# Transformer block with differential attention and a routed mixture of experts

A Trainium2 kernel in raw Bass, and a series of changes to it. Each change is traced through the code, then its result is given.

The kernel gives each engine its own instruction stream and orders the streams with explicit semaphores; one PSUM tensor, `ps`, is shared as eight banks of 512 floats. Attention runs as 24 units (six heads by four query tiles) in which PE, ACT, DVE and Pool work on neighbouring units at once. Routing then sends each of 512 tokens to 8 of 64 experts: Pool, DVE and PE build a table of 128-row blocks, from which come the token numbers in `slots` and, together with `bend`, the per-block codes in `steer`, while the shared expert runs between these steps. The expert loop gathers token rows into `xg`, transposes and multiplies them with weights held in four lanes, and scatters the results to `y_dram`. At the end SP loads those rows back in eight chunks through heap slots for the final reduction.

## The inputs

The reference program's inputs, by name, type and shape:

~~~text
x: float32 [1, 512, 1024]
c: float32 [1, 1024]
ctx: float32 [1, 256, 1024]
c_ctx: float32 [1024]
w_mod: float32 [1, 1024, 6144]
b_mod: float32 [1, 6144]
g_attn_pre: float32 [1, 1024]
g_attn_post: float32 [1, 1024]
w_in: float32 [1, 1024, 2560]
w_fourier: float32 [1, 4, 64, 64]
lambda_q1: float32 [1, 64]
lambda_k1: float32 [1, 64]
lambda_q2: float32 [1, 64]
lambda_k2: float32 [1, 64]
g_subln: float32 [1, 128]
w_out: float32 [1, 1024, 1024]
g_ffn_pre: float32 [1, 1024]
g_ffn_post: float32 [1, 1024]
w_router: float32 [1, 1024, 64]
router_bias: float32 [1, 64]
w_gate: float32 [1, 64, 1024, 256]
w_up: float32 [1, 64, 1024, 256]
w_down: float32 [1, 64, 256, 1024]
ws_gate: float32 [1, 1024, 256]
ws_up: float32 [1, 1024, 256]
ws_down: float32 [1, 256, 1024]
~~~

## The kernel

This version passes the check below. Parts that the changes do not touch are left out, as marked.

~~~python
import math
from contextlib import ExitStack
import concourse.bass as bass
from concourse import mybir
F32 = mybir.dt.float32
I32 = mybir.dt.int32
U32 = mybir.dt.uint32
ALU = mybir.AluOpType
ACT = mybir.ActivationFunctionType
AX = mybir.AxisListType.X
P = 128
D = 1024
KC = D // P
NLAT, NCTX = 512, 256
NT = NLAT // P
NCT = NCTX // P
NTOK = NLAT + NCTX
FW = 256
HEADS, HD = 6, 64
VD = 2 * HD
QKW = HEADS * VD
NE, TOPK, NGRP, TOPG = 64, 8, 8, 4
GE = NE // NGRP
DE = 256
MIXC = (FW + QKW) // P
EPS = 1e-6
LAM0 = 0.8 - 0.6 * math.exp(-0.3 * 0)
ROUTED_SCALE = 2.5
UNITS = HEADS * NT
U = 4
MAXOV = NLAT * TOPK // P - 1
TURNS = NE // U + MAXOV
SPAN, SPANS = 6, 8
assert SPAN * SPANS >= TURNS - 1
NB = (TURNS + 1) * U
SKIP = 100000.0
GU_W = KC * DE
WBUF = 3 * GU_W
FRONT = 8 * 512
NFRONT = 5
RBUFS = 7
C_ID, C_TRI, C_IOTA, C_LT, C_V, C_CC, C_SC = 0, 128, 256, 448, 512, 544, 672
C_MAP = 800
C_ROW = 802
C_ALL = 803
def at(index, size):
    return slice(index, index + size) if isinstance(index, int) else bass.ds(index, size)
def need(eng, sem, value):
    if not (isinstance(value, int) and value <= 0):
        eng.wait_ge(sem, value)
def build(nc, A):
    ctx = ExitStack()
    sb = lambda name, shape, dt=F32: ctx.enter_context(nc.sbuf_tensor(name, shape, dt))
    sem = lambda name: ctx.enter_context(nc.semaphore(name))
    with ctx:
# ... lines 56 to 59 left out
        sreg = sb("sreg", [P, 3072])
        freg = sb("freg", [P, 2560])
        grow = sb("grow", [P, 2, D])
        const = sb("const", [P, C_ALL])
        ones = sb("ones", [P, P])
        stat = sb("stat", [P, 4, 16])
# ... lines 66 to 76 left out
        rbias = sb("rbias", [P, NE])
        take = sb("take", [P, U], I32)
        put = sb("put", [P, U, 4], I32)
        ps = ctx.enter_context(nc.psum_tensor("ps", [P, 8, 512], F32))
        psf = ps[:].rearrange("p b n -> p (b n)")
        h2_dram = nc.dram_tensor("h2_rows", [NLAT, D], F32, kind="Internal").ap()
        y_dram = nc.dram_tensor("y_rows", [NLAT * TOPK, D], F32, kind="Internal").ap()
# ... lines 84 to 97 left out
        rt = qreg[:, 4096:6144]
        gsum, rank, idxf, skf, wkf, pf, bf = (rt[:, 1792 + 32 * i:1824 + 32 * i] for i in range(7))
        slots = rt[:, 0:5 * NB].bitcast(I32).rearrange("p (b k) -> p b k", k=5)
        steer = rt[0:1, 1408:1408 + NB + 3].bitcast(I32)
        table = rt[:, 1024:1024 + 2 * NB]
        prob = sreg[:].rearrange("p (s m n) -> p s m n", s=2, m=2)
        xctx = sreg[:, 0:2048].rearrange("p (t n) -> p t n", t=NCT)
        ropeA = sreg[:, 0:1024].rearrange("p (s n) -> p s n", s=2)
        ropeB = sreg[:, 1024:2048].rearrange("p (s n) -> p s n", s=2)
        srow = sreg[:, 0:2048].rearrange("p (s n) -> p s n", s=2)
        xgT = sreg[:, 0:2048].rearrange("p (s c n) -> p s c n", s=2, c=KC)
        hmid = sreg[:, 2048:2560].rearrange("p (s n) -> p s n", s=2)
        hmT = sreg[:, 2560:3072].rearrange("p (s c n) -> p s c n", s=2, c=2)
        lamv = sreg[:, 2048:2304].rearrange("p (i d) -> p i d", i=4)
        wbd = sreg[:, 2304:2560].rearrange("p (j n) -> p j n", j=2)
        bd = sreg[:, 2560:3072].rearrange("p (j s n) -> p j s n", j=2, s=2)
        ropet = freg[:, 1024:1536].rearrange("p (t s d) -> p t s d", t=NT, s=2)
        qz = freg[:, 0:512].rearrange("p (s m n) -> p s m n", s=2, m=2)
        onrm = freg[:, 512:768].rearrange("p (s n) -> p s n", s=2)
        junk = freg[:, 768:896]
        silc = grow[:, 1, 0:256].rearrange("p (c s) -> p c s", c=KC)
        osb = grow[:, 1, 256:512].rearrange("p (s n) -> p s n", s=2)
        FT = freg[:, 0:1024].rearrange("p (j n) -> p j n", j=2)
        aT = freg[:, 1024:2560].rearrange("p (s n) -> p s n", s=2)
        sq = freg[:, 1024:2048]
        yb = freg[:, 0:2048].rearrange("p (s n) -> p s n", s=2)
        gsil = freg[:, 2048:2560].rearrange("p (s n) -> p s n", s=2)
        ident = const[:, C_ID:C_ID + P]
        tri = const[:, C_TRI:C_TRI + P]
        iota = const[:, C_IOTA:C_IOTA + NB]
        cond_in, const_in, small_in, late_in = sem("cond_in"), sem("const_in"), sem("small_in"), sem("late_in")
        wbd_zero, wbd_in = sem("wbd_zero"), sem("wbd_in")
        x_in = [sem(f"x_in{t}") for t in range(NCT + NT)]
        item_in = [sem(f"item_in{s}") for s in range(NFRONT)]
        dve_step, pool_step = sem("dve_step"), sem("pool_step")
        setup = sem("setup")
        silc_ready, lam_sum, lam_exp = sem("silc_ready"), sem("lam_sum"), sem("lam_exp")
        squares, rms_ready, xn_ready = sem("squares"), sem("rms_ready"), sem("xn_ready")
        bd_done, bd_ready = sem("bd_done"), sem("bd_ready")
# ... lines 137 to 149 left out
        pv_done, o_copied, o_square, o_rms, o_normed = sem("pv_done"), sem("o_copied"), sem("o_square"), sem("o_rms"), sem("o_normed")
        ot_done, ot_out = sem("ot_done"), sem("ot_out")
        rowc_ready, row_done = sem("rowc_ready"), sem("row_done")
        row_out = [sem("row_out_act"), sem("row_out_dve")]
        pool_tick = sem("pool_tick")
        wo_done, y_square, y_rms, y_scaled, x1_ready = (sem(n) for n in ("wo_done", "y_square", "y_rms", "y_scaled", "x1_ready"))
        x1_square, x1_rms, h_scaled, h2_ready = (sem(n) for n in ("x1_square", "x1_rms", "h_scaled", "h2_ready"))
        h2_stored = [sem("h2_stored0"), sem("h2_stored1")]
        h2t_done, h2t_act, h2t_dve = sem("h2t_done"), sem("h2t_act"), sem("h2t_dve")
        logits_done, scores_ready, mask_ready, pos_done = sem("logits_done"), sem("scores_ready"), sem("mask_ready"), sem("pos_done")
        place_ready, places, table_copied, table_spread, xg_zero = (
            sem(n) for n in ("place_ready", "places", "table_copied", "table_spread", "xg_zero"))
        hot_ready, hot_used, slots_ready, steer_ready = sem("hot_ready"), sem("hot_used"), sem("slots_ready"), sem("steer_ready")
        sgu_done, s_gate, s_up, s_mid, smt_done, smt_out, sy_done, sy_out = (
            sem(n) for n in ("sgu_done", "s_gate", "s_up", "s_mid", "smt_done", "smt_out", "sy_done", "sy_out"))
        w_in = [sem(f"w_in{s}") for s in range(U)]
        take_ready, put_ready = sem("take_ready"), sem("put_ready")
        xg_in = [sem("xg_in0"), sem("xg_in1")]
        gu_done, gate_ready, mid_ready = sem("gu_done"), sem("gate_ready"), sem("mid_ready")
        mt_done, mt_out = sem("mt_done"), sem("mt_out")
        xt_done, xt_act, xt_dve = sem("xt_done"), sem("xt_act"), sem("xt_dve")
        dn_done, y_act, y_dve = sem("dn_done"), sem("y_act"), sem("y_dve")
        y_out = [sem("y_out0"), sem("y_out1")]
        moe_done = sem("moe_done")
        r_in = [sem(f"r_in{c}") for c in range(2 * NT)]
# ... lines 175 to 177 left out
        CHUNK_TILES = [range(2, 6), range(2, 6), range(6), range(6), range(6)]
# ... lines 179 to 187 left out
        def item(name):
            s = place[name] % NFRONT
            return ring[:, s * FRONT:(s + 1) * FRONT]
        def item_landed(eng, name):
            i = place[name]
            eng.wait_ge(item_in[i % NFRONT], 16 * (i // NFRONT + 1))
# ... lines 194 to 213 left out
        def landed_shared(eng):
            i = place["shgu"]
            eng.wait_ge(item_in[i % NFRONT], 16 * (i // NFRONT + 2))
        def wbuf(s):
            k = 1 + (s + 2) % U
            return heap[:, k * WBUF:(k + 1) * WBUF]
        def gate_up(buf):
            return buf[:, 0:2 * GU_W].rearrange("p (w c n) -> p w c n", w=2, c=KC)
        def down(buf):
            return buf[:, 2 * GU_W:].rearrange("p (c n) -> p c n", c=2)
        def done_scatters(g, u):
            k = (u - 3) // 2 + 1 if (u - 1) % 2 == 0 else (u - 4) // 2 + 1
            return g * (32 * U // 2) + 32 * k
        def ranks(c):
            k = 1 + c % RBUFS
            return heap[:, k * 4096:(k + 1) * 4096].rearrange("p (k n) -> p k n", k=TOPK)
# ... lines 230 to 232 left out
        def halves(bank):
            return ps[:, bank].rearrange("p (a w n) -> p a w n", a=2, w=2)
        def hot(t):
            area = (qreg[:, WBUF:], hreg[:, 0:TOPK * (P + 2 * NB)])[t % 2]
            ph = area[:, 0:TOPK * P].rearrange("p (k n) -> p k n", k=TOPK)
            bvw = area[:, TOPK * P:TOPK * (P + 2 * NB)].rearrange("p (k n) -> p k n", k=TOPK)
            return ph, bvw
# ... lines 240 to 276 left out
                    def pool_step_(e, c=c, width=width, slot=slot, n=n_rope):
                        e.wait_ge(roped, n)
                        lo = FW if c == 0 else 0
                        a, b = ropeA[:, slot, lo:width], ropeB[:, slot, lo:width]
                        e.tensor_tensor(a, a, b, ALU.add).then_inc(rope_sum, 1)
# ... lines 282 to 323 left out
        NSMALL, NLATE = 6, 7
        block = ctx.enter_context(nc.Block())
        @block.sync
        def _(sp):
            col = lambda a: a.rearrange("(p c) -> p c", c=KC)
            sp.dma_start(colc[:, 0], col(A["c"][0])).then_inc(cond_in, 16)
            sp.dma_start(colc[:, 1], col(A["c_ctx"])).then_inc(cond_in, 16)
            sp.dma_start(const[:], A["consts"]).then_inc(const_in, 16)
            xl = A["x"][0].rearrange("(t p) n -> t p n", p=P)
            xc = A["ctx"][0].rearrange("(t p) n -> t p n", p=P)
# ... lines 334 to 348 left out
            def load_expert(s, e):
                v = gate_up(wbuf(s))
                sp.dma_start(v[:, 0], A["w_gate"][0, e].rearrange("(p c) n -> p c n", c=KC)).then_inc(w_in[s], 16)
                sp.dma_start(v[:, 1], A["w_up"][0, e].rearrange("(p c) n -> p c n", c=KC)).then_inc(w_in[s], 16)
                sp.dma_start(down(wbuf(s)), A["w_down"][0, e].rearrange("(c p) n -> p c n", c=2)).then_inc(w_in[s], 16)
# ... lines 354 to 382 left out
            for c in range(2 * NT):
                if c >= RBUFS:
                    sp.wait_ge(r_red, c - RBUFS + 1)
                sp.dma_start(ranks(c), yv[c // 2, c % 2]).then_inc(r_in[c], 16)
            for t in range(NT):
# ... lines 388 to 394 left out
        def _(act):
# ... lines 396 to 438 left out
            def exps(n, h, qt):
                need(act, at_done, n - 1)
                for m in range(2):
                    act.wait_ge(nmax[m], n + 1)
                    act.activation(prob[:, qt % 2, m], psf[:, 1024 * m:1024 * m + NTOK], ACT.Exp,
                                   bias=stat[:, qt, m:m + 1], accum_out=stat[:, qt, 2 + m:3 + m]).then_inc(exped[m], 1)
            def at_evac(n, qt):
                act.wait_ge(at_done, n + 1)
                act.activation(aT[:, qt % 2, 0:512], ps[:, 4], ACT.Copy).then_inc(at_out[0], 1)
            def square(n, qt):
                act.wait_ge(pv_done, n + 1)
                act.wait_ge(combined, n + 1)
                act.activation(osb[:, qt % 2], ps[:, 6, 0:VD], ACT.Copy, scale=stat[:, qt, 4:5]).then_inc(o_copied, 1)
                act.wait_ge(o_copied, n + 1)
                act.activation(junk, osb[:, qt % 2], ACT.Square, accum_out=stat[:, qt, 7:8]).then_inc(o_square, 1)
            def ot_evac(n, h, qt):
                act.wait_ge(ot_done, n + 1)
                act.activation(mixT[:, at((2 + h) * NLAT + qt * P, P)], ps[:, 7, 0:P], ACT.Copy,
                               scale=gsub[:, 1:2]).then_inc(ot_out, 1)
# ... lines 458 to 487 left out
            def h2t_evac(t):
                act.wait_ge(h2t_done, t + 1)
                act.activation(hT2[:, 0:4, t * P:(t + 1) * P], ps[:, 4].rearrange("p (c n) -> p c n", c=4), ACT.Copy)\
                    .then_inc(h2t_act, 1)
# ... lines 492 to 506 left out
            def shared_gate(t):
                act.wait_ge(sgu_done, t + 1)
                if t >= 2:
                    act.wait_ge(s_mid, t - 1)
                act.activation(gsil[:, t % 2], ps[:, t % 2, 0:DE], ACT.Silu).then_inc(s_gate, 1)
                act.activation(sreg[:, 1024 + (t % 2) * DE:1024 + (t % 2) * DE + DE], ps[:, t % 2, DE:2 * DE], ACT.Copy)\
                   .then_inc(s_up, 1)
            def shared_out(t):
                act.wait_ge(smt_done, t + 1)
                act.activation(hmT[:, t % 2], ps[:, 6, 0:256].rearrange("p (c n) -> p c n", c=2), ACT.Copy)\
                   .then_inc(smt_out, 1)
            def shared_y(t):
                act.wait_ge(sy_done, t + 1)
                act.activation(shy[:, t], psf[:, 1024:2048], ACT.Copy).then_inc(sy_out, 1)
# ... lines 521 to 527 left out
            def x_evac(n, s):
                act.wait_ge(xt_done, n + 1)
                act.activation(xgT[:, s, 0:4], ps[:, 4].rearrange("p (c n) -> p c n", c=4), ACT.Copy)\
                   .then_inc(xt_act, 1)
            def mid_evac(n, s):
                act.wait_ge(mt_done, n + 1)
                act.activation(hmT[:, s], ps[:, 6, 0:256].rearrange("p (c n) -> p c n", c=2), ACT.Copy)\
                   .then_inc(mt_out, 1)
            def y_evac(b, u):
                act.wait_ge(put_ready, b + 1)
                act.wait_ge(dn_done, b + 1)
                w = put[:, u, 2:3].bitcast(F32)
                act.activation(yb[:, u % 2, 0:512], ps[:, 2], ACT.Copy, scale=w).then_inc(y_act, 1)
# ... lines 541 to 552 left out
            def act_ending(g):
                mid_evac(g * U - 1, 1)
                act.wait_ge(y_out[1], done_scatters(g, 0))
                y_evac(g * U - 1, U - 1)
# ... lines 557 to 577 left out
        def _(pe):
            mm = nc.tensor.matmul
            def modulation(m):
                item_landed(pe, f"mod{m}0")
                if m >= 2:
                    pe.wait_ge(mod_ready, m - 1 if m < 4 else m)
                w = [item(f"mod{m}{h}").rearrange("p (k n) -> p k n", k=4) for h in range(2)]
                for k in range(KC):
# ... lines 586 to 647 left out
            pe.wait_ge(*plan_proj["free"][-1])
            pe.wait_ge(roped, sum(1 for s, _ in plan_proj["free"] if s is roped))
            pe.wait_ge(turn_out, n_turn)
            pe.wait_ge(bd_ready, 1)
# ... lines 652 to 667 left out
            def scores(n, h, qt, m):
                if m == 0:
                    pe.wait_ge(q_staged, n + 1)
                need(pe, exped[m], n)
                mm(ps[:, 2 * m], qz[:, qt % 2, m], kT[:, at(h * NTOK, 512)], start=True, stop=True)
                mm(ps[:, 2 * m + 1, 0:256], qz[:, qt % 2, m], kT[:, at(h * NTOK + 512, 256)],
                   start=True, stop=True).then_inc(s_done[m], 1)
            def values(n, h, qt):
                pe.wait_ge(at_out[0], n + 1)
                pe.wait_ge(at_out[1], n + 1)
                need(pe, o_copied, n)
                for k in range(NCT + NT):
                    last = mm(ps[:, 6, 0:VD], aT[:, qt % 2, k * P:(k + 1) * P], vt[:, k, at(h * VD, VD)],
                              start=(k == 0), stop=(k == NCT + NT - 1))
                last.then_inc(pv_done, 1)
# ... lines 683 to 690 left out
            def turn_out_rows(n, qt):
                pe.wait_ge(o_normed, n + 1)
                need(pe, ot_out, n)
                nc.tensor.transpose(ps[:, 7, 0:P], onrm[:, qt % 2], ident).then_inc(ot_done, 1)
# ... lines 695 to 720 left out
            turn_out_rows(UNITS - 1, 3)
            pe.wait_ge(o_copied, UNITS)
            modulation(4)
            pe.wait_ge(ot_out, UNITS)
            modulation(5)
            pe.wait_ge(rowc_ready, 1)
            for i in range(8):
# ... lines 728 to 734 left out
                last.then_inc(row_done, 1)
            pe.wait_ge(ot_out, UNITS)
            item_landed(pe, "wo0")
            w = [item(f"wo{n}").rearrange("p (c n) -> p c n", c=MIXC) for n in range(2)]
# ... lines 739 to 775 left out
            def shared_gu(t):
                pe.wait_ge(*((s_up, t - 1) if t >= 2 else (y_scaled, NT)))
                for k in range(KC):
                    last = mm(ps[:, t % 2], hT2[:, k, t * P:(t + 1) * P], gu[:, :, k], start=(k == 0), stop=(k == KC - 1))
                last.then_inc(sgu_done, 1)
            def shared_down(t):
                pe.wait_ge(s_mid, t + 1)
                if t:
                    pe.wait_ge(smt_out, t)
                v = hmid[:, t % 2].rearrange("p (j c) -> p j c", c=2)
                for c in range(2):
                    last = nc.tensor.transpose(ps[:, 6, c * P:(c + 1) * P], v[:, :, c], ident)
                last.then_inc(smt_done, 1)
                pe.wait_ge(smt_out, t + 1)
                if t:
                    pe.wait_ge(sy_out, t)
                for n in range(2):
                    for c in range(2):
                        last = mm(ps[:, 2 + n], hmT[:, t % 2, c], dn[:, c, n * 512:(n + 1) * 512],
                                  start=(c == 0), stop=(c == 1))
                last.then_inc(sy_done, 1)
# ... lines 797 to 800 left out
            for t in range(NT):
                mm(ps[:, 4, t * NE:(t + 1) * NE], tri, mask[:, t], start=True, stop=(t == 0))
                for s in range(t):
                    mm(ps[:, 4, t * NE:(t + 1) * NE], ones[:], mask[:, s], start=False, stop=(s == t - 1))
            for t in range(NT):
                last = mm(ps[:, 5, 0:NE], ones[:], mask[:, t], start=(t == 0), stop=(t == NT - 1))
            last.then_inc(pos_done, 1)
            shared_gu(2)
# ... lines 809 to 811 left out
            for t in range(NT):
                pe.wait_ge(hot_ready, t + 1)
                pe.wait_ge(places, t + 1)
                ph, bvw = hot(t)
                for k in range(TOPK):
                    last = mm(ps[:, 7, 0:2 * NB], ph[:, k], bvw[:, k], start=(t == 0 and k == 0),
                              stop=(t == NT - 1 and k == TOPK - 1))
                last.then_inc(hot_used, 1)
            shared_down(2)
            pe.wait_ge(table_copied, 1)
            for a in range(2):
                for n in range(2):
                    mm(ps[64 * n:64 * n + 64, 4 + a, 0:2 * NB], ident[:, 64 * a:64 * a + 64], table,
                       start=True, stop=True)
            mm(ps[0:1, 0, 0:NB], const[:, C_MAP + 1:C_MAP + 2], table[:, 0:NB], start=True, stop=True)
            for u in range(U):
                last = mm(ps[0:1, 0, NB + u * (NB // U):NB + (u + 1) * (NB // U)], freg[:, 224 + u:225 + u],
                          ident[:, 0:NB // U], start=True, stop=True)
            last.then_inc(table_spread, 1)
            shared_down(3)
            def turn_x(n, s, k):
                pe.wait_ge(xg_in[s], 16 * (k + 1))
                for c in range(KC):
                    last = nc.tensor.transpose(ps[:, 4 + c // 4, (c % 4) * P:(c % 4 + 1) * P],
                                               xg[:, s].rearrange("p (j c) -> p j c", c=KC)[:, :, c], ident)
                last.then_inc(xt_done, 1)
            def pe_block(g, u):
                b = g * U + u
                first = isinstance(g, int) and b == 0
                code = pe.value_load(steer[0:1, at(u * (NB // U) + g, 1)], min_val=0, max_val=2 * (NE // U) - 1)
                if not first:
                    before = pe.value_load(steer[0:1, code_before(g, u)], min_val=0, max_val=2 * (NE // U) - 1)
                pe.wait_ge(w_in[u], 48 + 48 * (code >> 1))
                pe.wait_ge(xt_act, b + 1)
                pe.wait_ge(xt_dve, b + 1)
                need(pe, mid_ready, b - 1)
                gu = gate_up(wbuf(u))
                def gate_up_half(a):
                    for k in range(KC):
                        for f in range(2):
                            last = mm(halves(u % 2)[64 * f:64 * f + 64, a], xgT[:, u % 2, k, 64 * a:64 * a + 64],
                                      gu[:, :, k, P * f:P * f + P], start=(k == 0), stop=(k == KC - 1))
                    return last
                with pe.If((code & 1) > 0):
                    gate_up_half(1)
                gate_up_half(0).then_inc(gu_done, 1)
# ... lines 858 to 862 left out
            def code_before(g, u):
                return at((u - 1) % U * (NB // U) + (g if u else g - 1), 1)
            def mid_turn(b, u):
                pe.wait_ge(mid_ready, b)
                need(pe, mt_out, b - 1)
                for a in range(2):
                    last = nc.tensor.transpose(ps[:, 6, a * P:(a + 1) * P], hmid[:, (u - 1) % 2, a * P:(a + 1) * P], ident)
                last.then_inc(mt_done, 1)
            def down_turn(b, u, code):
                pe.wait_ge(mt_out, b)
                need(pe, y_act, b - 1)
                need(pe, y_dve, b - 1)
                dn = down(wbuf((u - 1) % U))
                def down_half(a):
                    m = hmT[:, (u - 1) % 2].rearrange("p a (c n) -> p a c n", c=2)
                    for c in range(2):
                        for n in range(2):
                            last = mm(ps[64 * n:64 * n + 64, 2 + a], m[:, a, c], dn[:, c, n * 512:(n + 1) * 512],
                                      start=(c == 0), stop=(c == 1))
                    return last
# ... lines 883 to 885 left out
            def pe_ending(g):
                code = pe.value_load(steer[0:1, code_before(g, 0)], min_val=0, max_val=2 * (NE // U) - 1)
                mid_turn(g * U, 0)
                down_turn(g * U, 0, code)
            pe.wait_ge(sy_out, NT)
            pe.wait_ge(slots_ready, 1)
            turn_x(0, 0, 0)
            pe.wait_ge(steer_ready, 1)
# ... lines 894 to 906 left out
        def _(dve):
            steps = [0]
            def link(ins):
                steps[0] += 1
                ins.then_inc(dve_step, 1)
                dve.wait_ge(dve_step, steps[0])
# ... lines 913 to 915 left out
            for t in range(NCT + NT):
                src = xctx[:, t] if t < NCT else xres[:, t - NCT]
                dve.wait_ge(x_in[t], 16)
                dve.wait_ge(rms_ready, t + 1)
                dve.tensor_scalar(xn[:, t], src, nrm[:, 2, t:t + 1], None, ALU.mult).then_inc(xn_ready, 1)
            for c in range(KC):
                dve.wait_ge(tlat_done, c + 1)
                dve.tensor_copy(hT[:, c, NCTX:], ps[:, c % 2]).then_inc(hlat_raw, 1)
            def modulation_out(m):
# ... lines 925 to 929 left out
                dve.tensor_tensor(modc[:, m], cols.rearrange("p (c s) -> p c s", c=KC)[:, :, 0:2],
                                  bmod[:, m].unsqueeze(2).broadcast_to([P, KC, 2]), ALU.add).then_inc(mod_ready, 1)
                dve.wait_ge(mod_ready, m + 1 if m < 2 else m + 2)
            dve.wait_ge(small_in, 16 * NSMALL)
            modulation_out(0)
# ... lines 935 to 952 left out
            dve.scalar_tensor_tensor(lam[:, 4:5], lam[:, 3:4], -LAM0, lam[:, 2:3], ALU.add, ALU.subtract)
            dve.tensor_scalar(gsub[:, 1:2], gsub[:, 0:1], 1.0 - LAM0, None, ALU.mult).then_inc(setup, 1)
            for step in plan_proj["dve"]:
                step(dve)
# ... lines 957 to 961 left out
            N_LINK = 2
            def alink(ins, n, k):
                ins.then_inc(dve_step, 1)
                dve.wait_ge(dve_step, att0 + k + 1 + n * N_LINK)
            att0 = steps[0]
            def at_evac(n, qt):
                dve.wait_ge(at_done, n + 1)
                dve.tensor_copy(aT[:, qt % 2, 512:768], ps[:, 5, 0:256]).then_inc(at_out[1], 1)
            def dve_unit(h, u):
# ... lines 971 to 973 left out
                for m in range(2):
                    dve.wait_ge(s_done[m], n + 1)
                    dve.tensor_reduce(st[:, m:m + 1], psf[:, 1024 * m:1024 * m + NTOK], AX, ALU.max, negate=True)\
                       .then_inc(nmax[m], 1)
                    if m == 0 and (not first or u >= 2):
                        at_evac(n - 2, (u - 2) % 4)
                dve.wait_ge(exped[0], n + 1)
                dve.wait_ge(exped[1], n + 1)
# ... lines 982 to 988 left out
            with dve.Fori(1, HEADS) as h:
                for u in range(NT):
                    dve_unit(h, u)
            steps[0] += N_LINK * UNITS
            at_evac(UNITS - 2, 2)
            at_evac(UNITS - 1, 3)
            for m in range(4, 6):
                modulation_out(m)
            dve.wait_ge(mod_ready, 7)
            dve.tensor_tensor(rowc[:, 0], modc[:, 2, :, 0], gain[:, 1], ALU.mult)
            dve.scalar_tensor_tensor(rowc[:, 1], modc[:, 4, :, 0], 1.0, gain[:, 2], ALU.add, ALU.mult)
            dve.tensor_copy(rowc[:, 2], modc[:, 3, :, 0])
            dve.tensor_tensor(rowc[:, 3], modc[:, 5, :, 0], gain[:, 3], ALU.mult).then_inc(rowc_ready, 1)
            for i in range(1, 8, 2):
                dve.wait_ge(row_done, i + 1)
                row_dst = (grow[:, 0], srow[:, 0], srow[:, 1], grow[:, 1])[i // 2]
                dve.tensor_copy(row_dst.rearrange("p (j c) -> p c j", c=KC)[:, 4:8],
                                ps[:, 5].rearrange("p (c j) -> p c j", c=4)).then_inc(row_out[1], 1)
            for half in range(2):
                dve.wait_ge(row_out[half], 4)
            def h2t_evac(t):
                dve.wait_ge(h2t_done, t + 1)
                dve.tensor_copy(hT2[:, 4:8, t * P:(t + 1) * P], ps[:, 5].rearrange("p (c n) -> p c n", c=4))\
                   .then_inc(h2t_dve, 1)
            for t in range(NT):
                b = 2 * (t % 2)
                dve.wait_ge(y_rms, t + 1)
                if t:
                    dve.wait_ge(x1_ready, t)
                dve.scalar_tensor_tensor(tmp1, psf[:, b * 512:b * 512 + D], nrm[:, 2, 6 + t:7 + t], grow[:, 0],
                                         ALU.mult, ALU.mult).then_inc(y_scaled, 1)
                dve.wait_ge(y_scaled, t + 1)
# ... lines 1021 to 1038 left out
            v8, idx = qreg[:, WBUF + 768:WBUF + 800], qreg[:, WBUF + 800:WBUF + 832].bitcast(U32)
            ovf = freg[:, 0:512]
            nb, bend, base = (ovf[:, 64 * i:64 * i + 64] for i in range(3))
            small = ovf[:, 192:256]
            ints = freg[:, 256:384].bitcast(I32)
            intl = freg[:, 384:416].bitcast(I32)
            cmp3 = freg[:, 416:480]
# ... lines 1046 to 1086 left out
            def pick_chosen(table_, out, j):
                for i in range(NT * TOPK):
                    t = i // TOPK
                    last = dve.scalar_tensor_tensor(pick[:, 2 * i + j], iota[:, 0:NE], idxf[:, i:i + 1],
                                                    table_[:, t * NE:(t + 1) * NE], ALU.is_equal, ALU.mult,
                                                    accum_out=out[:, i:i + 1])
                link(last)
# ... lines 1094 to 1116 left out
            for t in range(NT):
# ... lines 1118 to 1122 left out
                for k in range(TOPK):
                    i = t * TOPK + k
                    dve.tensor_scalar(bvw[:, k, 0:NB], iota[:, 0:NB], bf[:, i:i + 1], const[:, C_V + i:C_V + i + 1],
                                      ALU.is_equal, ALU.mult)
                    last = dve.tensor_scalar(bvw[:, k, NB:2 * NB], iota[:, 0:NB], bf[:, i:i + 1], wkf[:, i:i + 1],
                                             ALU.is_equal, ALU.mult)
                last.then_inc(hot_ready, 1)
            link(dve.tensor_scalar(cmp3, bend, const[:, C_ROW:C_ROW + 1], None, ALU.is_le))
            link(dve.tensor_reduce(small[:, 32:32 + U], cmp3.rearrange("p (j u) -> p u j", u=U), AX, ALU.add))
            link(dve.tensor_reduce(small[0:1, 43:44], bend[0:1, NE - U:NE], AX, ALU.max))
            dve.tensor_scalar(small[0:1, 40:41], small[0:1, 43:44], -1.0, None, ALU.add)
            dve.tensor_scalar(small[0:1, 41:42], small[0:1, 43:44], 32.0 * U // 2, None, ALU.mult)
            link(dve.tensor_scalar(small[0:1, 42:43], small[0:1, 43:44], 16.0 * U // 2, 16.0, ALU.mult, ALU.add))
            link(dve.tensor_copy(steer[:, NB:NB + 3], small[0:1, 40:43]))
            slots_flat = slots.rearrange("p b k -> p (b k)")
            def take_tokens(b, u):
                dve.tensor_copy(take[:, u:u + 1], slots_flat[:, at(b * 5, 1)]).then_inc(take_ready, 1)
            dve.wait_ge(hot_used, NT)
            dve.tensor_copy(table, ps[:, 7, 0:2 * NB]).then_inc(table_copied, 1)
            dve.wait_ge(table_copied, 1)
            emp, rowf = freg[:, 512:512 + NB], freg[:, 704:704 + NB]
            emp2, rowf2 = (freg[:, 896 + 384 * i:896 + 384 * i + 2 * NB].rearrange("p (a n) -> p a n", a=2) for i in range(2))
            link(dve.tensor_scalar(emp, table[:, 0:NB], 0.0, SKIP, ALU.is_equal, ALU.mult))
            link(dve.scalar_tensor_tensor(rowf, table[:, 0:NB], -1.0, emp, ALU.add, ALU.add))
            rowi = freg[:, 1664:1664 + NB].bitcast(I32)
            link(dve.tensor_copy(rowi, rowf))
            link(dve.tensor_scalar(slots[:, :, 0], rowi, 3, None, ALU.logical_shift_right))
            take_tokens(0, 0)
            take_tokens(1, 1)
            dve.wait_ge(table_spread, 1)
            tv, tw = ps[:, 4:6, 0:NB], ps[:, 4:6, NB:2 * NB]
            e2 = freg[0:1, 1856:1856 + NB]
            link(dve.tensor_scalar(e2, ps[0:1, 0, NB:2 * NB], float(NE // U - 1), 2.0, ALU.min, ALU.mult))
            by_lane = lambda v: v.rearrange("p (u t) -> p u t", u=U)
            dve.scalar_tensor_tensor(by_lane(steer[:, 0:NB]), ps[0:1, 0, 0:NB].rearrange("p (t u) -> p u t", u=U), 0.0,
                                     by_lane(e2), ALU.is_gt, ALU.add).then_inc(steer_ready, 1)
            dve.tensor_copy(slots.bitcast(F32)[:, :, 3:5].rearrange("p b a -> p a b"), tw)
            link(dve.tensor_scalar(emp2, tv, 0.0, SKIP, ALU.is_equal, ALU.mult))
            link(dve.scalar_tensor_tensor(rowf2, tv, 2.0, emp2, ALU.mult, ALU.add))
            dve.tensor_scalar(slots[:, :, 1:3].rearrange("p b a -> p a b"), rowf2, const[:, C_MAP + 1:C_MAP + 2], -2.0,
                              ALU.add, ALU.add).then_inc(slots_ready, 1)
            dve.wait_ge(slots_ready, 1)
            def take_rows(g, u):
                need(dve, y_out[u % 2], g * (32 * U // 2) + 32 * ((u - 4) // 2 + 1))
                dve.tensor_copy(put[:, u], slots_flat[:, at((g * U + u) * 5 + 1, 4)]).then_inc(put_ready, 1)
            def x_evac(n, s):
                dve.wait_ge(xt_done, n + 1)
                dve.tensor_copy(xgT[:, s, 4:8], ps[:, 5].rearrange("p (c n) -> p c n", c=4)).then_inc(xt_dve, 1)
            def dve_block(g, u):
                b = g * U + u
                first = isinstance(g, int) and b == 0
                take_tokens(b + 2, (u + 2) % U)
                take_rows(g, u)
                dve.wait_ge(gate_ready, b + 1)
                two = lambda v: v.rearrange("p (a n) -> p a n", a=2)
                dve.tensor_tensor(two(hmid[:, u % 2]), halves(u % 2)[:, :, 1], two(gsil[:, u % 2]), ALU.mult)\
                    .then_inc(mid_ready, 1)
                x_evac(b + 1, (u + 1) % 2)
                if not first:
                    y_evac(g, u)
            def y_evac(g, u):
                dve.wait_ge(dn_done, g * U + u)
                need(dve, y_out[(u - 1) % 2], done_scatters(g, u))
                dve.wait_ge(put_ready, g * U + u)
                w = put[:, (u - 1) % U, 3:4].bitcast(F32)
                dve.tensor_scalar(yb[:, (u - 1) % 2, 512:1024], ps[:, 3], w, None, ALU.mult).then_inc(y_dve, 1)
            dve.wait_ge(sy_out, NT)
            x_evac(0, 0)
            for u in range(U):
                dve_block(0, u)
            dve.wait_ge(steer_ready, 1)
            turns = dve.value_load(steer[0:1, NB:NB + 1], min_val=0, max_val=TURNS - 1) + 1
            with dve.Fori(0, SPANS) as q:
                with dve.If(q * SPAN + 1 < turns):
                    with dve.Fori(1, SPAN + 1) as i:
                        g = (q * SPAN + i).with_bounds(min_val=1, max_val=TURNS - 1)
                        with dve.If(g < turns):
                            for u in range(U):
                                dve_block(g, u)
            y_evac(turns, 0)
            def gate_half(t):
                dve.wait_ge(r_rms, t + 1)
                link(dve.scalar_tensor_tensor(dve_part(shy, t), dve_part(shy, t), nrm[:, 2, 14 + t:15 + t],
                                              dve_part(grow, 1), ALU.mult, ALU.mult))
                dve.tensor_tensor(dve_part(shy, t), dve_part(shy, t), dve_part(xres, t), ALU.add).then_inc(r_fin[1], 1)
            for c in range(2 * NT):
# ... lines 1209 to 1216 left out
        def _(pool):
            steps = [0]
            def link(ins):
                steps[0] += 1
                ins.then_inc(pool_step, 1)
                pool.wait_ge(pool_step, steps[0])
            link(pool.memset(mhalf[:], -0.5))
            def rms(i, ready):
                link(pool.tensor_scalar(nrm[:, 1, i:i + 1], nrm[:, 0, i:i + 1], 1.0 / D, EPS, ALU.mult, ALU.add))
                pool.tensor_tensor(nrm[:, 2, i:i + 1], nrm[:, 1, i:i + 1], mhalf[:], ALU.pow).then_inc(ready, 1)
# ... lines 1227 to 1231 left out
            def stage_q(n, h, qt):
                need(pool, s_done[1], n - 1)
                pool.tensor_tensor(qz[:, qt % 2], qT[:, at(h * NLAT + qt * P, P)].unsqueeze(1).broadcast_to([P, 2, P]),
                                   const[:, C_MAP:C_MAP + 2].unsqueeze(2).broadcast_to([P, 2, P]), ALU.mult)\
                    .then_inc(q_staged, 1)
# ... lines 1237 to 1250 left out
            def pool_unit(h, u, last=False):
                n = h * NT + u
                first = isinstance(h, int) and h == 0
                if not last:
                    stage_q(n + 1, h + (1 if u == NT - 1 else 0), (u + 1) % NT)
                if not first or u >= 3:
                    o_rms_(n - 3, (u - 3) % 4)
# ... lines 1258 to 1262 left out
            for u in range(NT):
                pool_unit(HEADS - 1, u, last=(u == NT - 1))
            o_rms_(UNITS - 3, 1)
            o_rms_(UNITS - 2, 2)
            o_rms_(UNITS - 1, 3)
            steps[0] += UNITS
            for t in range(NT):
                pool.wait_ge(y_square, t + 1)
# ... lines 1271 to 1286 left out
            for t in range(NT):
                if t >= 2:
                    pool.wait_ge(hot_used, t - 1)
                ph, _ = hot(t)
                for k in range(TOPK):
                    last = pool.tensor_scalar(ph[:, k], iota[:, 0:P], pf[:, t * TOPK + k:t * TOPK + k + 1], None, ALU.is_equal)
                last.then_inc(places, 1)
            def code_of(g, lane):
                return pool.value_load(steer[0:1, at(lane * (NB // U) + g, 1)], min_val=0, max_val=2 * (NE // U) - 1)
            def gather(b, u, code):
                pool.wait_ge(take_ready, b + 1)
                pool.sem_inc(pool_tick, 1)
                rows = lambda n: pool.indirect_dma_start(
                    xg[0:n, u % 2], None, h2_dram[:], bass.IndirectOffsetOnAxis(take[0:n, u % U:u % U + 1], 0),
                    bounds_check=NLAT - 1, oob_is_err=False).then_inc(xg_in[u % 2], 16)
                if code is None:
                    rows(P)
                else:
                    with pool.If((code & 1) > 0):
                        rows(P)
                    with pool.If((code & 1) < 1):
                        rows(P // 2)
            def pool_block(g, u):
                b = g * U + u
                first = isinstance(g, int) and b == 0
                ahead = code_of(g + (u + 2) // U, (u + 2) % U)
                if not first:
                    before = code_of(g if u else g - 1, (u - 1) % U)
                pool.wait_ge(xt_done, b + 1)
                gather(b + 2, u + 2, ahead)
                if not first:
                    scatter(b, u, before)
            def scatter(b, u, code):
                pool.wait_ge(put_ready, b)
                pool.wait_ge(y_act, b)
                pool.wait_ge(y_dve, b)
                pool.sem_inc(pool_tick, 1)
                rows = lambda a, n: pool.indirect_dma_start(
                    y_dram.rearrange("r (f n) -> (r f) n", f=2),
                    bass.IndirectOffsetOnAxis(put[0:n, (u - 1) % U, a:1 + a], 0),
                    yb[0:n, (u - 1) % 2, 512 * a:512 * a + 512], None,
                    bounds_check=2 * NLAT * TOPK - 1, oob_is_err=False).then_inc(y_out[(u - 1) % 2], 16)
                rows(0, P)
                with pool.If((code & 1) > 0):
                    rows(1, P)
                with pool.If((code & 1) < 1):
                    rows(1, 2)
            for s in h2_stored:
                pool.wait_ge(s, 16 * NT // 2)
            gather(0, 0, None)
            gather(1, 1, None)
            pool.wait_ge(steer_ready, 1)
            for u in range(U):
                pool_block(0, u)
            pool.wait_ge(steer_ready, 1)
            turns = pool.value_load(steer[0:1, NB:NB + 1], min_val=0, max_val=TURNS - 1) + 1
            with pool.Fori(0, SPANS) as q:
                with pool.If(q * SPAN + 1 < turns):
                    with pool.Fori(1, SPAN + 1) as i:
                        g = (q * SPAN + i).with_bounds(min_val=1, max_val=TURNS - 1)
                        with pool.If(g < turns):
                            for u in range(U):
                                pool_block(g, u)
            scatter(turns * U, 0, code_of(turns - 1, U - 1))
            counts = [pool.value_load(steer[0:1, NB + 1 + i:NB + 2 + i], min_val=0, max_val=16 * U * TURNS)
                      for i in range(2)]
            for x, i in ((y_out[0], 0), (y_out[1], 0), (xg_in[0], 1), (xg_in[1], 1)):
                pool.wait_ge(x, counts[i])
            pool.sem_inc(moe_done, 1)
            for t in range(NT):
# ... lines 1357 to 1361 left out
                pool.wait_ge(r_scaled, t + 1)
                pool.tensor_tensor(pool_part(shy, t), pool_part(shy, t), pool_part(grow, 1), ALU.mult).then_inc(r_gated, 1)
                pool.wait_ge(r_gated, t + 1)
                pool.tensor_tensor(pool_part(shy, t), pool_part(shy, t), pool_part(xres, t), ALU.add)\
                    .then_inc(r_fin[0], 1)
_OUT = ((1, NLAT, D), "float32")
def shape_tables():
# ... lines 1369 to 1371 left out
    c[:, C_ID:C_ID + P] = np.eye(P)
    c[:, C_TRI:C_TRI + P] = p[:, None] < p[None, :]
    c[:, C_IOTA:C_IOTA + NB] = np.arange(NB)
    c[:, C_ROW] = p
    g = np.arange(NGRP)
    c[:, C_LT:C_LT + 64] = (g[None, :] < g[:, None]).reshape(1, 64)
    t, k = np.arange(NT), np.arange(TOPK)
    c[:, C_V:C_V + 32] = ((t[None, :, None] * P + p[:, None, None]) * TOPK + k[None, None, :] + 1).reshape(P, 32)
    c[0:64, C_MAP], c[64:128, C_MAP + 1] = 1.0, 1.0
    j = np.arange(64)
# ... lines 1382 to 1396 left out
def kernel(**inputs):
# ... lines 1398 to 1402 left out
    for name, a in {**inputs, **shape_tables()}.items():
        a = np.ascontiguousarray(a)
        arrays[f"in_{name}"] = a
        args[name] = nc.dram_tensor(f"in_{name}", a.shape, mybir.dt.from_np(a.dtype), kind="ExternalInput").ap()
    args["out"] = nc.dram_tensor("out_x", _OUT[0], F32, kind="ExternalOutput").ap()
# ... lines 1408 to 1411 left out
~~~

## The check

Each version is built for the chip and then run in the instruction-level simulator with its race detector on. The run must end, and the outputs must be finite and agree with the reference within bounds. A version can fail by a data race (a PSUM bank conflict among them), a semaphore race, a deadlock, NaN or inf, wrong values, a read of memory that it has not written, or a refusal by the build. The simulator fills memory that was never written with NaN and refuses most reads of bytes that still belong to an earlier tile.

## Change 1, to the kernel above

~~~diff
--- before.py
+++ after.py
@@ -823,9 +823,9 @@
                 for n in range(2):
                     mm(ps[64 * n:64 * n + 64, 4 + a, 0:2 * NB], ident[:, 64 * a:64 * a + 64], table,
                        start=True, stop=True)
-            mm(ps[0:1, 0, 0:NB], const[:, C_MAP + 1:C_MAP + 2], table[:, 0:NB], start=True, stop=True)
+            mm(ps[0:1, 6, 0:NB], const[:, C_MAP + 1:C_MAP + 2], table[:, 0:NB], start=True, stop=True)
             for u in range(U):
-                last = mm(ps[0:1, 0, NB + u * (NB // U):NB + (u + 1) * (NB // U)], freg[:, 224 + u:225 + u],
+                last = mm(ps[0:1, 6, NB + u * (NB // U):NB + (u + 1) * (NB // U)], freg[:, 224 + u:225 + u],
                           ident[:, 0:NB // U], start=True, stop=True)
             last.then_inc(table_spread, 1)
             shared_down(3)
@@ -1152,9 +1152,9 @@
             dve.wait_ge(table_spread, 1)
             tv, tw = ps[:, 4:6, 0:NB], ps[:, 4:6, NB:2 * NB]
             e2 = freg[0:1, 1856:1856 + NB]
-            link(dve.tensor_scalar(e2, ps[0:1, 0, NB:2 * NB], float(NE // U - 1), 2.0, ALU.min, ALU.mult))
+            link(dve.tensor_scalar(e2, ps[0:1, 6, NB:2 * NB], float(NE // U - 1), 2.0, ALU.min, ALU.mult))
             by_lane = lambda v: v.rearrange("p (u t) -> p u t", u=U)
-            dve.scalar_tensor_tensor(by_lane(steer[:, 0:NB]), ps[0:1, 0, 0:NB].rearrange("p (t u) -> p u t", u=U), 0.0,
+            dve.scalar_tensor_tensor(by_lane(steer[:, 0:NB]), ps[0:1, 6, 0:NB].rearrange("p (t u) -> p u t", u=U), 0.0,
                                      by_lane(e2), ALU.is_gt, ALU.add).then_inc(steer_ready, 1)
             dve.tensor_copy(slots.bitcast(F32)[:, :, 3:5].rearrange("p b a -> p a b"), tw)
             link(dve.tensor_scalar(emp2, tv, 0.0, SKIP, ALU.is_equal, ALU.mult))
~~~

The PE matmuls that feed steer, and the two DVE instructions that read their result, use ps bank 6 in place of bank 0. Two things are to be checked: whether shared_out(2) has drained bank 6 before these matmuls write it, and whether DVE has finished its reads of ps[0:1, 6, 0:2 * NB] before the transposes of shared_down(3) write that bank.

shared_down(2) writes bank 6 with two transposes, then passes `pe.wait_ge(smt_out, t + 1)` at 3 before its down matmuls. The third smt_out comes from shared_out(2), the ACT copy out of `ps[:, 6, 0:256]`. The steer matmuls follow on PE, so the bank is drained when they write it.

NB is (47 + 1) * 4 = 192, so the results fill columns 0 to 383 of partition 0. After `last.then_inc(table_spread, 1)` PE enters shared_down(3), which waits for s_mid >= 4 and smt_out >= 3 and transposes into columns 0 to 255 of bank 6. DVE reads these results only after `dve.wait_ge(table_spread, 1)`. From there to its wait on sy_out it increments dve_step, steer_ready and slots_ready, and PE's first wait on one of these, `pe.wait_ge(slots_ready, 1)`, stands after shared_down(3).

The e2 read of columns 192 to 383 and the transposes are therefore unordered in one bank and quadrant, which the Trainium skill's "PSUM — Partial Sum Buffer" calls a collision that the hardware does not arbitrate. The transposes can also overwrite steer data before DVE reads it.

Verdict: it fails with a data race.

Result: the version failed with a data race.

~~~text
PsumBankConflict: PSUM bank conflict (core 0): DVE READ(ps) and the earlier PE WRITE(ps) both use PSUM bank 6, partitions 0-31, and nothing orders them: the earlier instruction is PE instruction #1219 and engine DVE is only synchronized with PE instructions through #1217. Two engines may not access one 2048-byte PSUM bank within the same 32-partition quadrant at the same time, reads included and whether or not their bytes overlap (here partitions 0-127 on PE and 0-0 on DVE): the bank is one single-ported RAM per partition and the hardware does not arbitrate. On trn2 the NEFF runs to completion and NRT reports TRAINIUM_NC_ERROR_TYPE_PSUM_COLLISION (NRT_EXEC_COMPLETED_WITH_ERR, code 1004), a colliding read can return corrupted data and a colliding Activation or DVE write is mostly dropped; measured for every pairing of a PE write, an Activation read or write and a DVE read or write in one block, clean across quadrants and across banks. Order the two with a semaphore wait, or put them on different banks. (neuron-cc's scheduler fences such pairs, in a pass concourse does not run; Tile serializes the accesses to each PSUM bank.)
[cut]
~~~

## Change 2, to the kernel above

~~~diff
--- before.py
+++ after.py
@@ -1187,6 +1187,8 @@
                 w = put[:, (u - 1) % U, 3:4].bitcast(F32)
                 dve.tensor_scalar(yb[:, (u - 1) % 2, 512:1024], ps[:, 3], w, None, ALU.mult).then_inc(y_dve, 1)
             dve.wait_ge(sy_out, NT)
+            take_tokens(0, 0)
+            take_tokens(1, 1)
             x_evac(0, 0)
             for u in range(U):
                 dve_block(0, u)
@@ -1299,13 +1301,10 @@
                 rows = lambda n: pool.indirect_dma_start(
                     xg[0:n, u % 2], None, h2_dram[:], bass.IndirectOffsetOnAxis(take[0:n, u % U:u % U + 1], 0),
                     bounds_check=NLAT - 1, oob_is_err=False).then_inc(xg_in[u % 2], 16)
-                if code is None:
+                with pool.If((code & 1) > 0):
                     rows(P)
-                else:
-                    with pool.If((code & 1) > 0):
-                        rows(P)
-                    with pool.If((code & 1) < 1):
-                        rows(P // 2)
+                with pool.If((code & 1) < 1):
+                    rows(P // 2)
             def pool_block(g, u):
                 b = g * U + u
                 first = isinstance(g, int) and b == 0
@@ -1333,9 +1332,10 @@
                     rows(1, 2)
             for s in h2_stored:
                 pool.wait_ge(s, 16 * NT // 2)
-            gather(0, 0, None)
-            gather(1, 1, None)
             pool.wait_ge(steer_ready, 1)
+            pool.wait_ge(slots_ready, 1)
+            gather(0, 0, code_of(0, 0))
+            gather(1, 1, code_of(0, 1))
             for u in range(U):
                 pool_block(0, u)
             pool.wait_ge(steer_ready, 1)
~~~

The first two gathers now wait for steer_ready and slots_ready and choose their row count by code, and DVE calls take_tokens(0, 0) and take_tokens(1, 1) after sy_out. Two things are to be checked: whether take_ready at b + 1 means that the column of take read by gather(b) is final, and whether every row of xg that turn_x transposes has been written.

The earlier take_tokens(0, 0) and take_tokens(1, 1) raise take_ready to 2. Once steer_ready and slots_ready are up, gather(0) needs only take_ready >= 1, and its indirect DMA reads `take[0:n, u % U:u % U + 1]`, column 0. DVE passes `dve.wait_ge(sy_out, NT)`, a count raised by ACT's shared_y, and writes column 0 again. No wait on xg_in[0] precedes that write, so it races with the gather's read.

The repeat stores the same token numbers, so this overlap alone would not change the rows on a chip. A second fault would: the repeats bring take_ready to 4, so gather(2) and gather(3) pass their waits for 3 and 4 without take_tokens(2, 2) and take_tokens(3, 3). That comes later, since gather(2) sits behind xt_done >= 1.

Bit 0 of a code is set when `table` has an entry in partitions 64 to 127. Otherwise those slots hold (100000 - 1) >> 3 = 12499, above NLAT - 1, and bounds_check drops them. rows(P // 2) thus leaves unwritten only rows that rows(P) also skipped.

Verdict: it fails with a data race.

Result: the version failed with a data race.

~~~text
RaceCondition: Single-core race (core 0)
WRITE(take) without proper synchronization with prior op READ(take) that updates xg_in0 to 16, but this WRITE only waited on xg_in0 >= 0.
Prior Instruction I-4483 :  PL DMACopy out=[dt.float32@hreg_set+4096:[[6144, 64], [1, 1024]]] in=[dt.float32@h2_rows_set:[[1024, 512], [1, 1024]], dt.int32@take_set:[[4, 64], [1, 1]], R[Pool_val_511_4481]] queue=qPoolDynamic mode=Copy oob_is_err=False cce_op=AluOpType.bypass single_packet=False ant_dge_precooked=False  update:S[xg_in0]+=16
Current Instruction I-3890 : DVE TensorCopy wait:S[sy_out]>=4 out=[dt.int32@take_set:[[4, 128], [1, 1]]] in=[dt.int32@heap_set+4096:[[32768, 128], [1, 1]]]  update:S[take_ready]++1
~~~

## Change 3, to the kernel above

~~~diff
--- before.py
+++ after.py
@@ -823,9 +823,9 @@
                 for n in range(2):
                     mm(ps[64 * n:64 * n + 64, 4 + a, 0:2 * NB], ident[:, 64 * a:64 * a + 64], table,
                        start=True, stop=True)
-            mm(ps[0:1, 0, 0:NB], const[:, C_MAP + 1:C_MAP + 2], table[:, 0:NB], start=True, stop=True)
+            mm(ps[0:1, 6, 0:NB], const[:, C_MAP + 1:C_MAP + 2], table[:, 0:NB], start=True, stop=True)
             for u in range(U):
-                last = mm(ps[0:1, 0, NB + u * (NB // U):NB + (u + 1) * (NB // U)], freg[:, 224 + u:225 + u],
+                last = mm(ps[0:1, 6, NB + u * (NB // U):NB + (u + 1) * (NB // U)], freg[:, 224 + u:225 + u],
                           ident[:, 0:NB // U], start=True, stop=True)
             last.then_inc(table_spread, 1)
             shared_down(3)
@@ -999,6 +999,8 @@
             dve.scalar_tensor_tensor(rowc[:, 1], modc[:, 4, :, 0], 1.0, gain[:, 2], ALU.add, ALU.mult)
             dve.tensor_copy(rowc[:, 2], modc[:, 3, :, 0])
             dve.tensor_tensor(rowc[:, 3], modc[:, 5, :, 0], gain[:, 3], ALU.mult).then_inc(rowc_ready, 1)
+            at_evac(UNITS - 2, 2)
+            at_evac(UNITS - 1, 3)
             for i in range(1, 8, 2):
                 dve.wait_ge(row_done, i + 1)
                 row_dst = (grow[:, 0], srow[:, 0], srow[:, 1], grow[:, 1])[i // 2]
@@ -1152,9 +1154,9 @@
             dve.wait_ge(table_spread, 1)
             tv, tw = ps[:, 4:6, 0:NB], ps[:, 4:6, NB:2 * NB]
             e2 = freg[0:1, 1856:1856 + NB]
-            link(dve.tensor_scalar(e2, ps[0:1, 0, NB:2 * NB], float(NE // U - 1), 2.0, ALU.min, ALU.mult))
+            link(dve.tensor_scalar(e2, ps[0:1, 6, NB:2 * NB], float(NE // U - 1), 2.0, ALU.min, ALU.mult))
             by_lane = lambda v: v.rearrange("p (u t) -> p u t", u=U)
-            dve.scalar_tensor_tensor(by_lane(steer[:, 0:NB]), ps[0:1, 0, 0:NB].rearrange("p (t u) -> p u t", u=U), 0.0,
+            dve.scalar_tensor_tensor(by_lane(steer[:, 0:NB]), ps[0:1, 6, 0:NB].rearrange("p (t u) -> p u t", u=U), 0.0,
                                      by_lane(e2), ALU.is_gt, ALU.add).then_inc(steer_ready, 1)
             dve.tensor_copy(slots.bitcast(F32)[:, :, 3:5].rearrange("p b a -> p a b"), tw)
             link(dve.tensor_scalar(emp2, tv, 0.0, SKIP, ALU.is_equal, ALU.mult))
~~~

The matmuls behind table_spread and their DVE readers use ps bank 6 in place of bank 0, and DVE runs the last two at_evac calls again after rowc_ready. Two things are to be checked: whether no PE write to ps bank 5 can meet the added at_evac reads, and whether DVE's reads of bank 6 end before shared_down(3) writes it.

DVE's row loop shows which bank PE fills: for odd i it passes `dve.wait_ge(row_done, i + 1)` and copies `ps[:, 5]`. PE enters the matching loop of eight after `pe.wait_ge(rowc_ready, 1)`. The added at_evac calls stand behind the instruction that increments rowc_ready, wait for at_done at 23 and 24, which earlier calls already met, and read `ps[:, 5, 0:256]`.

Between rowc_ready and its first row_done wait DVE increments only at_out[1], for the 25th and 26th time. UNITS is 24, and the waits in values ask for n + 1, so 24 at most, reached before. Nothing can hold PE's bank 5 write for i = 1 behind the second at_evac read. Both use all partitions of one bank, the collision described in the Trainium skill's "PSUM — Partial Sum Buffer".

Bank 6 holds a second fault. shared_down(3) waits for s_mid >= 4 and smt_out >= 3, then transposes into columns 0 to 255, while DVE reads columns 0 to 383 behind table_spread alone. It is met later, because the row loop precedes the routing on both engines.

Verdict: it fails with a data race.

Result: the version failed with a data race.

~~~text
PsumBankConflict: PSUM bank conflict (core 0): PE WRITE(ps) and the earlier DVE READ(ps) both use PSUM bank 5, partitions 0-31, and nothing orders them: the earlier instruction is DVE instruction #291 and engine PE is only synchronized with DVE instructions through #289. Two engines may not access one 2048-byte PSUM bank within the same 32-partition quadrant at the same time, reads included and whether or not their bytes overlap (here partitions 0-127 on DVE and 0-127 on PE): the bank is one single-ported RAM per partition and the hardware does not arbitrate. On trn2 the NEFF runs to completion and NRT reports TRAINIUM_NC_ERROR_TYPE_PSUM_COLLISION (NRT_EXEC_COMPLETED_WITH_ERR, code 1004), a colliding read can return corrupted data and a colliding Activation or DVE write is mostly dropped; measured for every pairing of a PE write, an Activation read or write and a DVE read or write in one block, clean across quadrants and across banks. Order the two with a semaphore wait, or put them on different banks. (neuron-cc's scheduler fences such pairs, in a pass concourse does not run; Tile serializes the accesses to each PSUM bank.)
[cut]
~~~
